# A change to a kernel

A Trainium2 kernel in raw Bass. Each change is traced through the code before it is run; then its result is given, and at the end why.

## The inputs

From the reference program:

~~~python
D_MODEL = 1024
BATCH = 1
SEQ = 512
DEPTH = 2
DEC_BATCH = 1
DEC_SEQ = 256
PAST_LEN = 128
GRID_W = 64
HEAD_DIM = 64
ROPE_THETA = 10000.0
NORM_EPS = 1e-6
Q_BLOCK = 128
A_Q_HEADS = 4
A_KV_HEADS = 2
CONV_CH = 256
CONV_WIDTH = 31
C_Q_HEADS = 4
C_KV_HEADS = 2
WINDOW = 128
GLA_HEADS = 4
GLA_DK = 64
GLA_DV = 64
GLA_RANK = 16
GLA_TAU = 16.0
GLA_CHUNK = 64
N_BRANCH = 4
BRANCH_W = 256
N_EXPERTS = 16
EXPERT_FF = 1024
EC_CAPACITY = 2
PLE_DIM = 256
A_COLS = (A_Q_HEADS + 2 * A_KV_HEADS) * HEAD_DIM
B_COLS = 2 * CONV_CH
C_COLS = (C_Q_HEADS + 2 * C_KV_HEADS) * HEAD_DIM
D_COLS = GLA_HEADS * (2 * GLA_DK + 2 * GLA_DV) + 2 * GLA_RANK
G_COLS = N_BRANCH * D_MODEL
IN_COLS = A_COLS + B_COLS + C_COLS + D_COLS + G_COLS
kernel_name = 'hybrid_parallel_encoder_ec_moe'
F32 = jnp.float32
~~~

The reference program's inputs, by name, type and shape:

~~~text
x_prompt: float32 [1, 512, 1024]
x_sample: float32 [1, 256, 1024]
p_prompt: float32 [2, 1, 512, 256]
p_sample: float32 [2, 1, 256, 256]
norm_mix: float32 [2, 1024]
w_in: float32 [2, 1024, 6688]
qk_norm: float32 [2, 2, 64]
sink_logit: float32 [2, 4]
conv_dw: float32 [2, 31, 256]
conv_dw_b: float32 [2, 256]
conv_ln_g: float32 [2, 256]
conv_ln_b: float32 [2, 256]
gla_w2: float32 [2, 2, 16, 256]
gla_b2: float32 [2, 2, 256]
gla_norm: float32 [2, 64]
w_branch: float32 [2, 4, 256, 1024]
w_out: float32 [2, 1024, 1024]
norm_ffn: float32 [2, 1024]
w_router: float32 [2, 1024, 16]
w_gate_e: float32 [2, 16, 1024, 1024]
w_up_e: float32 [2, 16, 1024, 1024]
w_down_e: float32 [2, 16, 1024, 1024]
norm_ple: float32 [2, 1024]
w_ple_gate: float32 [2, 1024, 1024]
w_ple_proj: float32 [2, 256, 1024]
norm_final: float32 [1024]
~~~

## The kernel

This version passes the check below. Parts that the changes do not touch are left out, as marked.

~~~python
from contextlib import ExitStack
import concourse.bass as bass
from concourse import mybir
import numpy as np
F32 = mybir.dt.float32
F32R = mybir.dt.float32r
I32 = mybir.dt.int32
U32 = mybir.dt.uint32
ALU = mybir.AluOpType
ACT = mybir.ActivationFunctionType
AX = mybir.AxisListType
DEPTH, D, SEQ, DEC = 2, 1024, 512, 256
TOK = SEQ + DEC
NT = TOK // 128
GROUPS = [(0, SEQ // 128), (SEQ // 128, NT)]
TILE_GROUP = [GROUPS[0]] * (SEQ // 128) + [GROUPS[1]] * (DEC // 128)
KT = D // 128
HD = 64
EPS = 1e-6
UC = 2592
IN_COLS = UC + 4 * D
# ... lines 22 to 24 left out
NE, CAPP, CAPS = 16, 2 * SEQ // 16, 2 * DEC // 16
CAP = CAPP + CAPS
# ... lines 27 to 37 left out
S_P = S_E + ES * NE
# ... lines 39 to 41 left out
LAND = [(R_E[j] + ES * NE // RING + (j < 8)) * 16 for j in range(RING)]
RAW, SPLIT = 8, 4
NF, FRAW, FSPLIT = NB * D // 128, 3, 2
F_ROPE, F_Z, F_ATT, F_CONV, F_GLA, F_SCAN, F_GLB, F_TAIL = 0, 5, 7, 16, 18, 24, 25, 31
NTAP = 8
F_UNITS = [n for n in range(48) if n >= 16 or n % 4 == 0]
T_N0, T_G, T_P, T_N1 = 0, 12, 24, 30
# ... lines 49 to 55 stand in the diff
AD_P, ADPL = 12, 24
K_ID = 0
K_WM = 128
K_CUM = K_WM + 384
K_IND = K_CUM + 6 * 128
K_GM = K_IND + 2
# ... lines 62 to 69 stand in the diff
    c[:, K_WM + 256:K_WM + 384] = np.where(i[None, :] <= i[:, None], 0, -1e30)
    same = (i[:, None] // 64) == (i[None, :] // 64)
    j, q = i[:, None], i[None, :]
# ... lines 73 to 77 left out
    for n, m in enumerate(mats):
        c[:, K_CUM + n * 128:K_CUM + (n + 1) * 128] = np.asarray(m, np.float32) / 16
# ... lines 80 to 85 left out
    def tables(pos, dim):
        inv = np.float32(10000.0) ** (-np.arange(0, dim, 2, dtype=np.float32) / np.float32(dim))
        a = pos.astype(np.float32)[:, None] * inv[None, :]
        return np.cos(a), np.sin(a)
    s = np.arange(SEQ)
# ... lines 91 to 93 left out
    ca = np.concatenate([rc, rc, cc, cc], 1)
    sa = np.concatenate([-rs, rs, -cs, cs], 1)
    cp = np.concatenate([tc, tc], 1)
    sp = np.concatenate([-ts, ts], 1)
# ... lines 98 to 100 left out
def build(nc, x_p, x_s, p_p, p_s, norm_mix, w_in, qk_norm, sink, conv_w, conv_b, ln_g, ln_b, gla_w2, gla_b2,
          gla_norm, w_branch, w_out, norm_ffn, w_router, w_gate, w_up, w_down, norm_ple, w_pg, w_pp,
          norm_final, consts, y_p, y_s):
    ctx = ExitStack()
    with ctx:
        def sb(name, shape, dt=F32):
            return ctx.enter_context(nc.sbuf_tensor(name, shape, dt))
        def sem(name):
            return ctx.enter_context(nc.semaphore(name))
        x_d = nc.dram_tensor("x_res", [TOK, D], F32).ap()
        g_d = nc.dram_tensor("gate_logits", [NF, 128, TOK], F32).ap()
        h2_d = nc.dram_tensor("h2_rows", [TOK, D], F32).ap()
        cst = sb("cst", [128, K_N])
# ... lines 114 to 122 left out
        wr = sb("wr", [128, KT, NE])
# ... lines 124 to 141 left out
        M0 = U0 + (NT * UC * 4 + 31) // 32 * 32
        MIX = 45568
        END = M0 + MIX + TOK * 4
        fence = sb("fence", [128, (END - base) // 4])
        assert nc.sbuf_base <= nc.sbuf_usable_end
        def at(name, shape, off, dt=F32):
            return nc.alloc_sbuf_tensor_at(name, shape, dt, offset=off)
        raw = [at(f"raw{i}", [128, 1024], R0 + i * 4096) for i in range(RAW)]
        raw += [at(f"raw{RAW + i}", [128, 1024], H0 + i * 4096) for i in range(RING - RAW)]
        hT = [at(f"hT{n}", [128, KT, TOK], H0 + n * KT * TOK * 4, F32R) for n in range(2)]
        merged = at("merged", [128, KT, TOK], H0 + KT * TOK * 4)
        u = at("u", [128, NT, UC], U0)
        rows = at("rows", [128, NT, D], U0)
        gain = at("gain", [128, D], U0 + NT * D * 4)
        pp = at("pp", [128, NT, D], U0 + (NT * D + D) * 4)
        xnb = at("xnb", [128, 2, D], U0 + (2 * NT * D + D) * 4)
        prow = at("prow", [128, NT, PLE], U0 + (2 * NT * D + D) * 4)
        h2b = pp
        h2t = [raw[4 + n][:].rearrange("p (k n) -> p k n", n=128) for n in range(4)]
        gsig = at("gsig", [128, NT, 512], M0 + 4 * 8192)
        whi = [at(f"whi{n}", [128, 1024], M0 + n * 4096, F32R) for n in range(SPLIT)]
        wlo = [at(f"wlo{n}", [128, 1024], M0 + (SPLIT + n) * 4096, F32R) for n in range(SPLIT)]
        oT = [at(f"oT{n}", [128, 2, TOK], M0 + 4 * 8192 + n * 2 * TOK * 4, F32R) for n in range(2)]
        ur = at("ur", [128, NT, UC], U0, F32R)
        ublk = u[:, :, 0:2048].rearrange("p t (b h n) -> p t b h n", h=2, n=256)
        urblk = ur[:, :, 0:2048].rearrange("p t (b h n) -> p t b h n", h=2, n=256)
        gates0 = at("gates0", [128, NB, NT, 128], M0 + 4 * 8192)
        gates = (gates0, u[:, :, 2048:2560].rearrange("p t (i n) -> p i t n", n=128))
        fhi = [at(f"fhi{n}", [128, KT, 128], R0 + (4 + 2 * n) * 4096, F32R) for n in range(FSPLIT)]
        flo = [at(f"flo{n}", [128, KT, 128], R0 + (5 + 2 * n) * 4096, F32R) for n in range(FSPLIT)]
        fout = [raw[3][:, 0:TOK], at("fout1", [128, TOK], M0 + MIX)[:]]
        e_at = [H0 + 4 * 4096, H0 + 2 * KT * TOK * 4]
        def moe(name, shape, dt=F32):
            n = 4
            for v in shape[1:]:
                n *= v
            off = e_at[0]
            e_at[0] = (off + n + 31) // 32 * 32
            assert e_at[0] <= e_at[1]
            return at(name, shape, off, dt)
        xe = moe("xe", [CAP, D])
        xeT = [moe(f"xeT{n}", [128, KT, CAP], F32R) for n in range(2)]
# ... lines 184 to 189 stand in the diff
        lsm = moe("lsm", [128, NT])
        scores = moe("scores", [64 + NE, DEC])
        upper = moe("upper", [NE, 2, CAPP])
# ... lines 193 to 200 stand in the diff
        top = moe("top", [64 + NE, CAPP])
        topi = moe("topi", [64 + NE, CAPP], U32)
        m_at = [M0]
        def mix(name, shape, dt=F32):
# ... lines 205 to 209 left out
            assert m_at[0] <= M0 + MIX, name
            return at(name, shape, off, dt)
# ... lines 212 to 251 left out
        m_at[0] = M0
        la = at("la", [128, NT, 512], M0 + 4 * 8192)
# ... lines 254 to 258 left out
        BOTH = m_at[0] - M0
# ... lines 260 to 262 left out
        w3 = at("w3", [98, 512], M0 + BOTH, F32R)
        assert m_at[0] <= M0 + 4 * 8192
        PS = ctx.enter_context(nc.psum_tensor("PS", [128, 8, 512], F32))
# ... lines 266 to 270 left out
        s_used = sem("s_used")
        s_xin = [sem(f"s_xin{i}") for i in range(NT)]
# ... lines 273 to 283 left out
        s_tlo = sem("s_tlo")
        s_acc = sem("s_acc")
        s_ea = sem("s_ea")
# ... lines 287 to 339 left out
        s_ga = sem("s_ga")
        s_sil = sem("s_sil")
        s_hid = sem("s_hid")
# ... lines 343 to 349 stand in the diff
        w_out_f = w_out.rearrange("l k n -> (l k) n")
        wg_f = w_gate.rearrange("l e k n -> (l e k) n")
        wu_f = w_up.rearrange("l e k n -> (l e k) n")
# ... lines 353 to 364 left out
        def branch_bank(k):
            kind, m = T_UNITS[k]
            return PS[:, (4, 3, 5)[m] if kind == "D" else 3, :].rearrange("p (k n) -> p k n", n=256)
# ... lines 368 to 377 left out
        P_DVE, P_ACT = 3, 9
        def pp_bank(n):
            return (1, 4, 5)[n % 3]
# ... lines 381 to 387 stand in the diff
            return {F_Z + 1: 2, F_CONV + 1: 4}.get(f, 6)
        def gate_evicted(l, f):
# ... lines 390 to 392 left out
        def wait_alone(eng, sem_, value):
            value = eng.to_reg(value)
            eng.wait_ge(s_cst, 16)
            eng.wait_ge(sem_, value)
        def accumulated(eng, chunks, step_, t):
            if t < NT - 1:
                eng.wait_ge(s_acc, chunks * (NT - 1) + (t + 1))
            else:
                eng.wait_ge(s_used, step_ + (1 + SPLIT))
        @block.sync
        def _(sp):
            def fetch(j, src, r0, nk, c0, n):
                sp.dma_start(cols(raw[j], nk, n),
                             src[bass.ds(r0, nk * 128), :][:, bass.ds(c0, n)].rearrange("(k p) n -> p k n", p=128)
# ... lines 407 to 410 left out
            def load_x(t, l=0):
                src = x_d[t * 128:(t + 1) * 128, :]
                if l == 0:
                    src = x_p[0, t * 128:(t + 1) * 128, :] if t < 4 else x_s[0, (t - 4) * 128:(t - 3) * 128, :]
                sp.dma_start(rows[:, t, :], src).then_inc(s_xin[t], 16)
            load_x(0)
            sp.dma_start(gain[:], norm_mix[0:1, :].broadcast_to([128, D])).then_inc(s_id, 16)
            sp.dma_start(cst[:, 0:128], consts[:, 0:128]).then_inc(s_id, 16)
            for l in range(DEPTH):
                for ck in range(NCH):
                    for j in range(4):
                        load(l * SPL + ck * 4 + j, ck % 2 * 4 + j, w_in_f, l * D + j * 256, 2, ck * CW, CW)
                        if l == 0 and ck == 0 and j == 0:
                            load_x(1)
                    if l == 0 and ck == 0:
                        for t in range(2, NT):
                            load_x(t)
                        sp.dma_start(cst[:, 128:K_N], consts[:, 128:K_N]).then_inc(s_cst, 16)
                def load_gate(f):
# ... lines 430 to 433 left out
                    sp.dma_start(raw[f % FRAW][:].rearrange("p (k n) -> p k n", n=128),
                                 w_in_f[bass.ds(l * D, D), UC + f % NB * D + f // NB * 128:UC + f % NB * D + f // NB * 128 + 128]
                                 .rearrange("(k p) n -> p k n", p=128)).then_inc(s_fraw[f % FRAW], 16)
                def load_branch(g):
                    sp.wait_ge(s_lo, l * SPL + (S_G + g + 1))
                    sp.dma_start(raw[g][:].rearrange("p (k n) -> p k n", n=128),
                                 w_br_f[bass.ds(l * (NB * 256), NB * 256), g * 128:(g + 1) * 128]
# ... lines 441 to 469 left out
                for g in range(2, 10):
                    if g < 8:
                        load_gates(g)
                    if g >= 2:
                        j = g - 2
                        load(l * SPL + (S_O + j), j, w_out_f, l * D + (j % 4) * 256, 2, (j // 4) * 512, 512)
# ... lines 476 to 480 left out
                for n, (src, t0, nt) in enumerate(((p_p, 0, 4), (p_s, 4, 2))):
                    sp.dma_start(prow[:, t0:t0 + nt, :],
                                 src.rearrange("l a s d -> (l a s) d")[bass.ds(l * (nt * 128), nt * 128), :]
                                 .rearrange("(t p) d -> p t d", p=128)).then_inc(s_pin, 16)
# ... lines 485 to 488 left out
                def expert(e, s):
                    if s < 16:
                        fetch(s % RING, (wg_f, wu_f)[s // 4 % 2], l * (NE * D) + e * D + s % 4 * 256, 2, s // 8 * 512, 512)
                    else:
                        j = s - 16
                        fetch(s % RING, wd_f, l * (NE * FF) + e * FF + (j // 4 * 512 + j % 2 * 256), 2, j // 2 % 2 * 512, 512)
# ... lines 495 to 504 left out
                store_row(NT - 1)
                for s in range(1, 4):
# ... lines 507 to 515 stand in the diff
                with sp.Fori(0, NE - 1) as e:
# ... lines 517 to 528 stand in the diff
                sp.dma_start(dst, rows[:, t, :]).then_inc(s_yo, 16)
            sp.wait_ge(s_yo, 16 * NT)
        @block.gpsimd
        def _(pool):
            def wait(s, value):
                if isinstance(value, int):
                    pool.wait_ge(s, value)
                else:
                    wait_alone(pool, s, value)
            def load_gain(row):
                pool.dma_start(gain[:], row.broadcast_to([128, D])).then_inc(s_gain, 16)
            def store_x(ed):
                for t in range(NT):
                    wait(s_ed, ed + (t + 1))
                    pool.dma_start(x_d[t * 128:(t + 1) * 128, :], rows[:, t, :]).then_inc(s_xst[t], 16)
            def stored(n):
                for t in range(NT):
                    wait(s_xst[t], n * 16)
# ... lines 547 to 551 left out
            for l in range(DEPTH):
                wait(s_ea, l * AAPL + 6 + 6)
                for k in range(2):
                    src = qk_norm.rearrange("l k d -> l (k d)")[bass.ds(l, 1), k * HD:(k + 1) * HD]
                    for h in ((0, 1, 2, 3) if k == 0 else (4, 5)):
                        pool.dma_start(gqk[:, h, :], src.broadcast_to([128, HD])).then_inc(s_small, 16)
                pool.dma_start(sink_b[:], sink[bass.ds(l, 1), :].broadcast_to([128, 4])).then_inc(s_small, 16)
                pool.dma_start(cw[:], conv_w.rearrange("l c w -> (l c) w")[bass.ds(l * 256, 256), :]
                               .rearrange("(h p) w -> p h w", p=128)).then_inc(s_small, 16)
                pool.dma_start(cb[:], conv_b.rearrange("l (c o) -> (l c) o", o=1)[bass.ds(l * 256, 256), :]
                               .rearrange("(h p) o -> p (h o)", p=128), allow_slow_non_contiguous=True).then_inc(s_small, 16)
                pool.dma_start(lng[:], ln_g[bass.ds(l, 1), :].broadcast_to([128, 256])).then_inc(s_small, 16)
                pool.dma_start(lnb[:], ln_b[bass.ds(l, 1), :].broadcast_to([128, 256])).then_inc(s_small, 16)
                pool.dma_start(gng[:], gla_norm[bass.ds(l, 1), :].broadcast_to([128, HD])).then_inc(s_small, 16)
                for k in range(3):
                    for n in range(2):
                        pool.dma_start(w2b[32 * k + 16 * n:32 * k + 16 * n + 16, 256 * n:256 * n + 256],
                                       gla_w2.rearrange("l n r c -> (l n r) c")[bass.ds(l * 32 + n * 16, 16), :]
                                       ).then_inc(s_small, 16)
                pool.dma_start(w2b[96:98, :], gla_b2.rearrange("l n c -> l (n c)")[bass.ds(l, 1), :]
                               .broadcast_to([2, 512])).then_inc(s_small, 16)
                pool.dma_start(wr[:], w_router.rearrange("l k n -> (l k) n")[bass.ds(l * D, D), :]
                               .rearrange("(k p) n -> p k n", p=128)).then_inc(s_small, 16)
                NSM = 20 * 16
                wait(s_small, l * NSM + NSM)
                wait(s_cst, 16)
                nc.gpsimd.tensor_scalar(gqk[:, 4:6, :], gqk[:, 4:6, :], 8.0, None, ALU.mult)
                nc.gpsimd.tensor_scalar(gng[:], gng[:], 8.0, None, ALU.mult).then_inc(s_smallx, 1)
                wait(s_ea, l * AAPL + 36 + 6)
                for t in range(NT):
# ... lines 582 to 593 left out
                    if t >= 2:
                        wait(s_tC, l * NT + t - 1)
                    nc.gpsimd.tensor_tensor(rC[:, t % 2], twice(c1), twice(c2), ALU.add)
                    pool.drain().then_inc(s_rC, 1)
                wait(s_tA, l * NT + NT)
                wait(s_tC, l * NT + NT)
                nc.gpsimd.memset(zT[:], 0.0).then_inc(s_zpad, 1)
                wait(s_ob, l * NT + NT)
# ... lines 602 to 605 left out
                for g in range(8):
                    G = gates[g % 2]
                    wait(s_gm[0], l * 8 + g + 1)
                    wait(s_gm[1], l * 8 + g + 1)
                    nc.gpsimd.tensor_tensor(G[:, 0], G[:, 0], G[:, 1], ALU.add).then_inc(s_ga1, 1)
                    pool.drain()
                    wait(s_gm[2], l * 8 + g + 1)
                    nc.gpsimd.tensor_tensor(G[:, 0], G[:, 0], G[:, 2], ALU.add).then_inc(s_ga2, 1)
                    pool.drain()
                    wait(s_gm[3], l * 8 + g + 1)
                    nc.gpsimd.tensor_tensor(merged[:, g, :].rearrange("p (t n) -> p t n", n=128), G[:, 0], G[:, 3],
                                            ALU.add).then_inc(s_mg, 1)
                wait(s_mg, l * 8 + 8)
                wait(s_used, l * SPL + (S_O + SPLIT))
                load_gain(norm_ffn[bass.ds(l, 1), :])
                store_x(l * ADPL + 6 + 6)
                wait(s_xn, l * 18 + 12)
                load_gain(norm_ple[bass.ds(l, 1), :])
                nc.gpsimd.memset(scores[:], -1.0).then_inc(s_scz, 1)
                stored(l * 2 + 1)
                for t in range(NT):
                    wait(s_h2[t], l * 16 + 16)
# ... lines 628 to 646 stand in the diff
                    store_x(l * ADPL + AD_P + 6 + 6)
                else:
                    load_gain(norm_final.rearrange("(a d) -> a d", a=1))
        @block.scalar
        def _(act):
            A = nc.scalar.activation
            act.drain().then_inc(s_thi, 2)
            act.drain().then_inc(s_ea, 6)
# ... lines 655 to 674 left out
            def mean_square(t):
                A(xnb[:, t % 2, :], rows[:, t, :], ACT.Square, scale=1.0 / 32, accum_out=ms[:, t:t + 1])
# ... lines 677 to 695 left out
            def u_out(l, ck, t):
# ... lines 697 to 707 left out
                A(u[:, t, ck * CW:(ck + 1) * CW], PS[:, t, 0:CW], ACT.Copy).then_inc(s_ea, 1)
            warm(ACT.Sqrt)
            for t in range(2):
                act.wait_ge(s_xin[t], 16)
# ... lines 712 to 718 left out
            for t in range(2, 3):
                act.wait_ge(s_xin[t], 16)
                norm_square(0, T_N0, t)
                root(t)
            act.wait_ge(s_xin[3], 16)
            norm_square(0, T_N0, 3)
            root(3)
            for l in range(DEPTH):
                norm_hi(l, T_N0, 2)
                if l == 0:
                    act.wait_ge(s_xin[4], 16)
# ... lines 730 to 732 left out
                if l == 0:
                    act.wait_ge(s_xin[5], 16)
# ... lines 735 to 922 left out
                def p_out(n):
                    p_done(act, l, n)
                    act.wait_ge(s_h2[n % 6], l * 16 + 16)
                    A(pp[:, n % 6, n // 6 * 512:n // 6 * 512 + 512], PS[:, pp_bank(n), :], ACT.Copy).then_inc(s_pp1, 1)
# ... lines 927 to 931 left out
                    p_out(n)
                for c in range(2):
# ... lines 934 to 940 stand in the diff
                        if s in (3, 11):
                            c = s // 8
                            act.wait_ge(s_used, done)
                            A(sil[:, c * 512:(c + 1) * 512], PS[0:CAP, c, :], ACT.Silu).then_inc(s_sil, 1)
                        if s == 11:
# ... lines 946 to 966 stand in the diff
                    norm_hi(l, T_N2, t)
                    if t + 2 < NT:
                        act.wait_ge(s_xin[t + 2], (2 * l + 3) * 16)
                        norm_square(l, T_N2, t + 2)
                        root(t + 2)
                def gate(c, t):
# ... lines 973 to 975 left out
                    A(gsig[:, t, :], PS[:, t, :], ACT.Sigmoid).then_inc(s_ea, 1)
# ... lines 977 to 986 left out
                last = l == DEPTH - 1
                def squared(t):
                    act.wait_ge(s_ed, l * ADPL + (AD_P + 6 + t + 1 + 6))
                    if last:
# ... lines 991 to 998 left out
                if last:
# ... lines 1000 to 1019 left out
        def _(dve):
            V = nc.vector
            dve.drain().then_inc(s_lo, RAW)
            dve.drain().then_inc(s_tlo, 2)
# ... lines 1024 to 1032 left out
            def t_lo(j, dst, src, hi_part):
                dve.wait_ge(s_thi, j + 1 + 2)
                V.tensor_tensor(dst, src, hi_part.bitcast(F32), ALU.subtract).then_inc(s_tlo, 1)
# ... lines 1036 to 1073 left out
            for l in range(DEPTH):
# ... lines 1075 to 1079 left out
                for ck in range(NCH):
                    for n in range(4 if ck else 0):
                        lo(l * SPL + ck * 4 + n, (ck % 2) * 4 + n, 2 * CW)
                    if ck == 1:
                        dve.wait_ge(s_ea, l * AAPL + 6 + 6)
# ... lines 1085 to 1100 left out
                dve.wait_ge(s_ea, l * AAPL + 36 + 6)
# ... lines 1102 to 1145 left out
                def tap(n):
                    k, c = n // 2, n % 2
                    z = zT[:, c, k:k + AW]
                    if k == 0:
                        V.tensor_scalar(zacc[:, c, :], z, cw[:, c, 0:1], cb[:, c:c + 1], ALU.mult,
                                        ALU.add).then_inc(s_conv, 1)
                    else:
                        dve.wait_ge(s_conv, l * (2 * CONVW) + n - 1)
                        V.scalar_tensor_tensor(zacc[:, c, :], z, cw[:, c, k:k + 1], zacc[:, c, :], ALU.mult,
                                               ALU.add).then_inc(s_conv, 1)
                for k in range(NTAP):
                    tap(k)
                for n in range(51):
                    if n < 48:
# ... lines 1160 to 1164 left out
                        else:
# ... lines 1166 to 1172 left out
                            if h == 3:
                                dve.drain()
                                V.tensor_tensor(sk[:, 4 * t:4 * t + 4], nm[:, n - 3:n + 1], sink_b[:],
                                                ALU.add).then_inc(s_sk, 1)
# ... lines 1177 to 1214 left out
                for t in range(NT):
# ... lines 1216 to 1222 left out
                    V.tensor_tensor(zn[:, t % 2, :], zn[:, t % 2, :], lnb[:], ALU.add).then_inc(s_zn, 1)
# ... lines 1224 to 1292 left out
                for n in range(NT + 1):
# ... lines 1294 to 1321 left out
                    if n >= 1:
                        V.tensor_tensor(osq[:], u[:, m, QD:QD + 256], u[:, m, QD:QD + 256], ALU.mult)
                        dve.drain()
                        V.tensor_reduce(oss[:, m, :], heads(osq[:]), AX.X, ALU.add)
# ... lines 1326 to 1355 left out
                def out_evac(c, t):
                    accumulated(dve, l * CPL + (C_O + c), l * SPL + (S_O + 4 * c + 3), t)
                    if c == 0:
                        dve.wait_ge(s_xin[t], (2 * l + 2) * 16)
                    r = rows[:, t, c * 512:(c + 1) * 512]
                    V.tensor_tensor(r, r, PS[:, t, :], ALU.add).then_inc(s_ed, 1)
                def o_lo(j):
                    lo(l * SPL + (S_O + j), j, 1024 if j < 8 else 512)
# ... lines 1364 to 1370 stand in the diff
                p_lo(l, 1)
                o_lo(6)
                p_lo(l, 2)
# ... lines 1374 to 1387 left out
                for n in range(P_DVE):
                    p_out(n)
                dve.wait_ge(s_rt, l * NT + NT)
                pr = PS[:, 0, 0:NT * NE].rearrange("p (t e) -> p t e", e=NE)
                V.tensor_reduce(lmx[:], pr, AX.X, ALU.max)
                dve.drain()
                V.tensor_tensor(lg[:], pr, bc(lmx[:], NE), ALU.subtract).then_inc(s_lm, 1)
                dve.wait_ge(s_le, l + 1)
                V.tensor_reduce(lsm[:], lg[:], AX.X, ALU.add)
# ... lines 1397 to 1399 left out
                V.tensor_tensor(lg[:], lg[:], bc(lmx[:], NE), ALU.mult).then_inc(s_af, 1)
                dve.wait_ge(s_aft, l + 1)
                dve.wait_ge(s_scz, l + 1)
                for h in range(2):
                    V.tensor_copy(scores[32 * h:32 * h + NE, :], PS[0:NE, 3, h * DEC:(h + 1) * DEC])
                V.tensor_copy(scores[64:64 + NE, :], PS[0:NE, 2, 0:DEC])
# ... lines 1406 to 1414 left out
                V.tensor_copy(upper[:, 1, :], top[32:32 + NE, ::-1])
                V.tensor_scalar(upper[:, 0, :], topi[32:32 + NE, ::-1], float(DEC), None, ALU.add)
                V.tensor_copy(lower[:], topi[0:NE, :])
                V.tensor_scalar(pick[:, 0, CAPP:CAP], topi[64:64 + NE, 0:CAPS], float(SEQ), None, ALU.add)
                V.tensor_copy(pick[:, 1, CAPP:CAP], top[64:64 + NE, 0:CAPS])
                dve.drain()
                V.tensor_tensor(first[:], top[0:NE, :], upper[:, 1, :], ALU.is_ge)
                V.tensor_tensor(pick[:, 1, 0:CAPP], top[0:NE, :], upper[:, 1, :], ALU.max)
                V.tensor_copy(pick[:, 0, 0:CAPP], upper[:, 0, :])
                dve.drain()
                V.copy_predicated(pick[:, 0, 0:CAPP], first[:].bitcast(I32), lower[:])
                dve.drain().then_inc(s_pick, 1)
# ... lines 1427 to 1433 stand in the diff
                for c in range(2):
                    k = slice(4 * c, 4 * c + 4)
# ... lines 1436 to 1442 stand in the diff
                            c = s // 8
                            dve.wait_ge(s_used, l * SPL + e * ES + (S_E + s + 1 + SPLIT))
                            dve.wait_ge(s_sil, l * 32 + e * 2 + (c + 1))
                            h = sil[:, c * 512:(c + 1) * 512]
                            V.tensor_tensor(h, h, PS[0:CAP, 2 + c, :], ALU.mult).then_inc(s_hid, 1)
                        if s == 11:
# ... lines 1449 to 1459 stand in the diff
                    norm_lo(l, T_N2, t)
                    if t + 2 < NT:
                        norm_out(l, 2, t + 2)
                def gated(c, t):
                    dve.wait_ge(s_ea, l * AAPL + (AA_P + 6 * c + t + 1 + 6))
                    if 6 * c + t >= P_DVE:
                        dve.wait_ge(s_pp1, l * P_ACT + 6 * c + t - P_DVE + 1)
                    V.tensor_tensor(gsig[:, t, :], gsig[:, t, :], pp[:, t, c * 512:(c + 1) * 512], ALU.mult)
                    dve.drain()
                    r = rows[:, t, c * 512:(c + 1) * 512]
                    V.tensor_tensor(r, r, gsig[:, t, :], ALU.add).then_inc(s_ed, 1)
# ... lines 1471 to 1478 left out
                last = l == DEPTH - 1
                def next_norm(t):
                    if last:
                        normalise(DEPTH * 3, DEPTH * 18, t, rows[:, t, :])
# ... lines 1483 to 1488 left out
                if last:
# ... lines 1490 to 1504 left out
        def _(pe):
# ... lines 1506 to 1508 left out
            def transposes(j, b, blocks, free, np_=128, w=128):
                sm_, v = free
                pe.wait_ge(sm_, v)
                for n, x in enumerate(blocks):
                    m = nc.tensor.transpose(PS[:, 6 + b, n * np_:(n + 1) * np_], x, ident[0:np_, 0:np_])
                m.then_inc(s_tp, 1)
            def norm_t(l, n, j0, t, src, plain=False):
                pe.wait_ge(s_xn, l * 18 + (n * 6 + t + 1))
                for c in range(2):
# ... lines 1518 to 1520 left out
                    else:
                        free = (s_tlo, l * TLL + lo_count(j - 2) + 2)
# ... lines 1523 to 1563 left out
            for l in range(DEPTH):
# ... lines 1565 to 1574 left out
                pe.wait_ge(s_ea, l * AAPL + 36 + 6)
# ... lines 1576 to 1654 left out
                def branch_transposes(k):
                    if k < 9:
                        pe.wait_ge(s_tlo, l * TLL + (T_G + k + 2))
# ... lines 1658 to 1788 left out
                for g in range(8):
                    pe.wait_ge(s_lo, l * SPL + (S_G + g + 1 + RAW))
                    w = [x[g % SPLIT][:].rearrange("p (k n) -> p k n", n=128) for x in (whi, wlo)]
                    for i in range(NB):
                        if g >= 1:
                            pe.wait_ge(s_gm[i], l * 8 + g)
                        elif i < 3:
                            pe.wait_ge(s_tlo, l * TLL + (T_G + (9, 11, 12)[i] + 2))
# ... lines 1797 to 1803 left out
                def p_t(t):
                    transposes(None, t % 2, [prow[:, t, k * 128:(k + 1) * 128] for k in range(2)],
                               (s_tlo, l * TLL + lo_count(T_P + t - 2) + 2))
                def p_product(n):
                    c, t = n // 6, n % 6
                    if n in (0, 6):
                        pe.wait_ge(s_lo, l * SPL + (S_PP + 2 * c + 2 + RAW))
# ... lines 1811 to 1817 stand in the diff
                    for k in range(2):
                        m = product(PS[:, pp_bank(n), :], (oT[0][:, k, s], oT[1][:, k, s]),
                                    (whi[2 * c + k][:, 0:512], wlo[2 * c + k][:, 0:512]), k == 0, k == 1)
# ... lines 1821 to 1827 stand in the diff
                         release)
                def out_tile(t):
                    for j in range(5, 8):
                        out_step(j, [t], t == NT - 1)
                def router(t):
                    pe.wait_ge(s_thi, l * TPL + (T_N1 + 2 * t + 2 + 2))
                    for k in range(KT):
                        mm = nc.tensor.matmul(PS[:, 0, t * NE:(t + 1) * NE], h2t[t % 4][:, k, :],
# ... lines 1836 to 1838 left out
                    norm_t(l, 1, T_N1, t, h2b[:, t, :], True)
                for j in range(5):
                    if j < 4:
# ... lines 1842 to 1848 stand in the diff
                        p_t(j)
                p_t(5)
                out_tile(0)
# ... lines 1852 to 1857 left out
                pe.wait_ge(s_tlo, l * TLL + lo_count(T_P + 5) + 2)
# ... lines 1859 to 1866 left out
                for t in range(NT):
                    b, o = (3, t) if t < 4 else (2, t - 4)
                    mm = nc.tensor.transpose(PS[0:NE, b, o * 128:(o + 1) * 128], lg[:, t, :], ident)
# ... lines 1870 to 1872 left out
                wait_alone(pe, s_pick, l + 1)
                for n in range(2):
                    mm = nc.tensor.transpose(PS[0:CAP, 0, n * NE:(n + 1) * NE], pick[:, n, :], ident[0:NE, 0:NE])
# ... lines 1876 to 1882 stand in the diff
                               (s_thi, l * TPL + (T_E + c - 1 + 2)), CAP)
                def expert_steps(e, s0, n, bank, x, k0, first, last):
                    for j in range(n):
                        pe.wait_ge(s_lo, l * SPL + e * ES + (S_E + s0 + j + 1 + RAW))
                        w = [cols(x_[(s0 + j) % SPLIT], 2, 512) for x_ in (whi, wlo)]
                        for k in range(2):
                            kk = k0 + 2 * j + k
                            m = product(PS[0:CAP, bank, :], (x[0][:, kk, :], x[1][:, kk, :]), (w[0][:, k, :], w[1][:, k, :]),
# ... lines 1891 to 1897 stand in the diff
                        expert_steps(e, 8 * c, 4, c, xeT, 0, True, True)
                        if c == 1:
                            pe.wait_ge(s_hid, l * 32 + e * 2 + 1)
                            transposes(None, 0, [sil[:, k * 128:(k + 1) * 128] for k in range(4)], (s_tlo, tl), CAP)
                        expert_steps(e, 8 * c + 4, 4, 2 + c, xeT, 0, True, True)
                    pe.wait_ge(s_tlo, tl + 1)
                    expert_steps(e, 16, 2, 4, hidT, 0, True, False)
# ... lines 1905 to 1918 stand in the diff
                    pe.wait_ge(*normed(l, T_N2, t))
                    chunk(l * SPL + S_P, 512, g_free(0), [t], t == NT - 1)
                    if t + 2 < NT:
                        norm_t(l, 2, T_N2, t + 2, xnb[:, t % 2, :])
# ... lines 1923 to 1939 left out
def kernel(**inputs):
# ... lines 1941 to 1944 left out
    for name in _NAMES:
        a = np.asarray(inputs[name])
        if name == "conv_dw":
            a = a.transpose(0, 2, 1)
        arrays[f"in_{name}"] = np.ascontiguousarray(a)
# ... lines 1950 to 1952 left out
    for n, s in (("out_prompt", SEQ), ("out_sample", DEC)):
        args.append(nc.dram_tensor(n, [1, s, D], F32, kind="ExternalOutput").ap())
# ... lines 1955 to 1957 left out
~~~

## The check

Each version is built for the chip and then run in the instruction-level simulator with its race detector on. The run must end, and the outputs must be finite and agree with the reference within bounds. A version can fail by a data race, a semaphore race, a deadlock, NaN or inf, wrong values, a read of memory that it has not written, or a refusal by the build. The simulator fills memory that was never written with NaN and refuses most reads of bytes that still belong to an earlier tile.

## Change 1, to the kernel above

~~~diff
--- before.py
+++ after.py
@@ -49,7 +49,7 @@
 T_UNITS = [("AB", 0), ("AB", 1), ("C", 0), ("AB", 2), ("AB", 3), ("C", 1), ("AB", 4), ("AB", 5), ("C", 2),
            ("D", 0), ("D", 1), ("D", 2)]
 T_E = T_N1 + 12
-T_N2 = T_E + 4 * NE + 2
+T_N2 = T_E + 4 * NE
 TPL = T_N2 + 12
 C_O, C_P, CPL = 6, 8, 10
 AA_P, AAPL = 36, 48
@@ -62,8 +62,12 @@
 K_RA = K_GM + 512
 K_RC = K_RA + 2 * 4 * HD
 K_N = K_RC + 2 * 4 * HD
+NBK = 2
+K_TOK = K_N
+K_ALL = K_TOK + NBK * 128
 def shape_constants():
-    c = np.zeros((128, K_N), np.float32)
+    c = np.zeros((128, K_ALL), np.float32)
+    c[:, K_TOK:K_ALL] = np.arange(NBK * 128)
     i = np.arange(128)
     c[:, K_ID:K_ID + 128] = np.eye(128)
     c[:, K_WM:K_WM + 128] = np.where(i[None, :] >= i[:, None], 0, -1e30)
@@ -184,6 +188,8 @@
         sil = moe("sil", [CAP, FF])
         hidT = [moe(f"hidT{n}", [128, KT, CAP], F32R) for n in range(2)]
         ye = moe("ye", [CAP, D])
+        token = moe("token", [CAP, NBK * 128])
+        hot = moe("hot", [CAP, NBK * 128])
         e_at[:] = [M0 + 4 * 8192 + NT * 512 * 4, END]
         lg = moe("lg", [128, NT, NE])
         lmx = moe("lmx", [128, NT])
@@ -193,8 +199,9 @@
         lower = moe("lower", [NE, CAPP])
         first = moe("first", [NE, CAPP])
         pick = moe("pick", [NE, 2, CAP])
-        idxT = moe("idxT", [CAP, NE + 1], U32)
+        idxT = moe("idxT", [CAP, NE], U32)
         gateT = moe("gateT", [CAP, NE])
+        idx_l = moe("idx_l", [CAP, 1])
         idx_g = moe("idx_g", [CAP, 1], U32)
         idx_s = moe("idx_s", [CAP, 1], U32)
         e_at[:] = [U0 + (2 * NT * D + 3 * D) * 4, M0]
@@ -343,7 +350,7 @@
         s_y = sem("s_y")
         s_sca = sem("s_sca")
         s_pin = sem("s_pin")
-        s_ppm, s_pp0, s_pp1 = sem("s_ppm"), sem("s_pp0"), sem("s_pp1")
+        s_unit, s_taken, s_pp1 = sem("s_unit"), sem("s_taken"), sem("s_pp1")
         s_yo = sem("s_yo")
         w_in_f = w_in.rearrange("l k n -> (l k) n")
         w_br_f = w_branch.rearrange("l b k n -> (l b k) n")
@@ -381,7 +388,7 @@
         def p_done(eng, l, n):
             c, t = n // 6, n % 6
             if t < NT - 1:
-                eng.wait_ge(s_ppm, (2 * l + c) * (NT - 1) + t + 1)
+                eng.wait_ge(s_unit, l * (2 * (NT - 1) + 2 * NBK) + c * (NT - 1) + t + 1)
             else:
                 eng.wait_ge(s_used, l * SPL + S_PP + 2 * c + 2 + SPLIT)
         def gate_bank(f):
@@ -507,9 +514,10 @@
                     sp.wait_ge(s_lo, l * SPL + (S_PP + s + 1 + RAW))
                     expert(0, s)
                 sp.wait_ge(s_rt, l * NT + NT)
+                sp.dma_start(token[:], consts[0:CAP, K_TOK:K_ALL]).then_inc(s_pin, 16)
                 for s in range(4, RAW):
                     expert(0, s)
-                sp.wait_ge(s_ga, l * (17 * 16) + 16)
+                sp.wait_ge(s_ga, l * (16 * 16) + 16)
                 for s in range(RING, ES):
                     sp.wait_ge(s_lo, l * SPL + (S_E + s - RING + 1 + RAW))
                     expert(0, s)
@@ -517,12 +525,21 @@
                     for s in range(ES):
                         sp.wait_ge(s_lo, l * SPL + e * ES + (S_E + ES + s - RING + 1 + RAW))
                         expert(e + 1, s)
-                for j in range(8):
+                def load_pg(j):
                     sp.wait_ge(s_lo, l * SPL + (S_P + j - RING + 1 + RAW))
                     fetch(j, wpg_f, l * D + j % 4 * 256, 2, j // 4 * 512, 512)
+                def reload(t):
+                    sp.dma_start(rows[:, t, :], x_d[t * 128:(t + 1) * 128, :]).then_inc(s_xin[t], 16)
+                for j in range(4):
+                    load_pg(j)
+                sp.wait_ge(s_sca, l * 256 + 240)
+                for t in range(NBK):
+                    reload(t)
+                for j in range(4, 8):
+                    load_pg(j)
                 sp.wait_ge(s_sca, l * 256 + 256)
-                for t in range(NT):
-                    sp.dma_start(rows[:, t, :], x_d[t * 128:(t + 1) * 128, :]).then_inc(s_xin[t], 16)
+                for t in range(NBK, NT):
+                    reload(t)
             for t in range(NT):
                 sp.wait_ge(s_xn, DEPTH * 18 + t + 1)
                 dst = y_p[0, t * 128:(t + 1) * 128, :] if t < 4 else y_s[0, (t - 4) * 128:(t - 3) * 128, :]
@@ -628,19 +645,27 @@
                 wait(s_idx, l + 1)
                 pool.indirect_dma_start(out=xe[:], out_offset=None, in_=h2_d,
                                         in_offset=bass.IndirectOffsetOnAxis(ap=idxT[:, 0:1], axis=0)).then_inc(s_ga, 16)
-                with pool.Fori(0, NE) as e:
+                def add_rows(e):
+                    wait(s_y, l * 32 + e * 2 + 2)
+                    pool.indirect_dma_start(out=x_d, out_offset=bass.IndirectOffsetOnAxis(ap=idx_s[:, 0:1], axis=0),
+                                            in_=ye[:], in_offset=None, compute_op=ALU.add).then_inc(s_sca, 16)
+                with pool.Fori(0, NE - 1) as e:
                     nc.gpsimd.tensor_copy(idx_s[:], idxT[:, bass.ds(e, 1)])
                     wait(s_tp, l * TPL + e * 4 + (T_E + 2))
-                    wait(s_ga, l * (17 * 16) + e * 16 + 16)
+                    wait(s_ga, l * (16 * 16) + e * 16 + 16)
                     nc.gpsimd.tensor_copy(idx_g[:], idxT[:, bass.ds(e + 1, 1)])
                     pool.drain()
                     pool.indirect_dma_start(out=xe[:], out_offset=None, in_=h2_d,
                                             in_offset=bass.IndirectOffsetOnAxis(ap=idx_g[:, 0:1], axis=0)
                                             ).then_inc(s_ga, 16)
-                    wait(s_y, l * 32 + e * 2 + 2)
-                    pool.indirect_dma_start(out=x_d, out_offset=bass.IndirectOffsetOnAxis(ap=idx_s[:, 0:1], axis=0),
-                                            in_=ye[:], in_offset=None, compute_op=ALU.add).then_inc(s_sca, 16)
+                    add_rows(e)
                     wait(s_sca, l * 256 + e * 16 + 16)
+                nc.gpsimd.tensor_copy(idx_s[:], idxT[:, NE - 1:NE])
+                pool.drain()
+                for t in range(NBK):
+                    wait(s_xin[t], (2 * l + 3) * 16)
+                add_rows(NE - 1)
+                wait(s_sca, l * 256 + 256)
                 wait(s_xn, l * 18 + 18)
                 if l < DEPTH - 1:
                     load_gain(norm_mix[l + 1:l + 2, :])
@@ -934,7 +959,7 @@
                     t_hi(l * TPL + (T_E + c), xeT[0][:, 4 * c:4 * c + 4, :], tbank(c, 4, CAP))
                 e_hi(2)
                 e_hi(3)
-                with act.Fori(0, NE) as e:
+                def expert_act(e, last):
                     for s in range(ES):
                         done = l * SPL + e * ES + (S_E + s + 1 + SPLIT)
                         j = l * TPL + e * 4 + (T_E + 2)
@@ -946,21 +971,24 @@
                             t_hi(j, hidT[0][:, 0:4, :], tbank(0, 4, CAP))
                         if s == 17:
                             t_hi(j + 1, hidT[0][:, 4:8, :], tbank(1, 4, CAP))
-                        if s == 19:
+                        if s == 19 and not last:
                             t_hi(j + 2, xeT[0][:, 0:4, :], tbank(0, 4, CAP))
-                        if s == 21:
+                        if s == 21 and not last:
                             t_hi(j + 3, xeT[0][:, 4:8, :], tbank(1, 4, CAP))
                         if s in (21, 23):
                             c = (s - 21) // 2
                             wait_alone(act, s_used, done)
                             A(ye[:, c * 512:(c + 1) * 512], PS[0:CAP, 4 + c, :], ACT.Copy,
-                              scale=gateT[:, bass.ds(e, 1)]).then_inc(s_y, 1)
+                              scale=gateT[:, NE - 1:NE] if last else gateT[:, bass.ds(e, 1)]).then_inc(s_y, 1)
                         n = (s + 4) % RING
                         hi_part(l * SPL + e * ES + (S_E + s + 4), n, 1024,
                                 l * LAND[n] + e * 32 + (R_E[n] * 16 + 16 + (s + 4) // RING * 16))
+                with act.Fori(0, NE - 1) as e:
+                    expert_act(e, False)
+                expert_act(NE - 1, True)
                 warm(ACT.Sqrt)
-                for t in range(2):
-                    act.wait_ge(s_xin[t], (2 * l + 3) * 16)
+                for t in range(NBK):
+                    act.wait_ge(s_taken, l * (P_DVE + NBK) + P_DVE + t + 1)
                     norm_square(l, T_N2, t)
                     root(t)
                 for t in range(NT):
@@ -1364,7 +1392,7 @@
                 def p_out(n):
                     p_done(dve, l, n)
                     dve.wait_ge(s_h2[n], l * 16 + 16)
-                    V.tensor_copy(pp[:, n, 0:512], PS[:, pp_bank(n), :]).then_inc(s_pp0, 1)
+                    V.tensor_copy(pp[:, n, 0:512], PS[:, pp_bank(n), :]).then_inc(s_taken, 1)
                 o_lo(4)
                 o_lo(5)
                 p_lo(l, 0)
@@ -1427,7 +1455,7 @@
                 dve.wait_ge(s_pickt, l + 1)
                 V.tensor_copy(idxT[:, 0:NE], PS[0:CAP, 0, 0:NE])
                 dve.drain().then_inc(s_idx, 1)
-                V.tensor_copy(idxT[:, NE:NE + 1], PS[0:CAP, 0, 0:1])
+                V.tensor_copy(idx_l[:], PS[0:CAP, 0, NE - 1:NE])
                 V.tensor_copy(gateT[:], PS[0:CAP, 0, NE:2 * NE])
                 for n in range(2):
                     lo(l * SPL + (S_E + n), n, 1024, RING)
@@ -1436,7 +1464,14 @@
                     t_lo(l * TPL + (T_E + c), xeT[1][:, k, :], tbank(c, 4, CAP), xeT[0][:, k, :])
                 for n in range(2, 4):
                     lo(l * SPL + (S_E + n), n, 1024, RING)
-                with dve.Fori(0, NE) as e:
+                def add_back(t):
+                    dve.wait_ge(s_xin[t], (2 * l + 3) * 16)
+                    for c in range(2):
+                        dve.wait_ge(s_unit, l * (2 * (NT - 1) + 2 * NBK) + 2 * (NT - 1) + 2 * t + c + 1)
+                        r = rows[:, t, c * 512:(c + 1) * 512]
+                        m = V.tensor_tensor(r, r, PS[:, 2 * t + c, :], ALU.add)
+                    m.then_inc(s_taken, 1)
+                def expert_dve(e, last):
                     for s in range(ES):
                         j = l * TPL + e * 4 + (T_E + 2)
                         if s in (7, 15):
@@ -1449,11 +1484,21 @@
                             t_lo(j, hidT[1][:, 0:4, :], tbank(0, 4, CAP), hidT[0][:, 0:4, :])
                         if s == 17:
                             t_lo(j + 1, hidT[1][:, 4:8, :], tbank(1, 4, CAP), hidT[0][:, 4:8, :])
-                        if s == 19:
+                        if s == 19 and not last:
                             t_lo(j + 2, xeT[1][:, 0:4, :], tbank(0, 4, CAP), xeT[0][:, 0:4, :])
-                        if s == 21:
+                        if s == 12 and last:
+                            dve.wait_ge(s_pin, l * 48 + 48)
+                            V.tensor_scalar(hot[:], token[:], idx_l[:, 0:1], None, ALU.is_equal)
+                        if s == 21 and not last:
                             t_lo(j + 3, xeT[1][:, 4:8, :], tbank(1, 4, CAP), xeT[0][:, 4:8, :])
+                        if s == 23 and last:
+                            add_back(0)
                         lo(l * SPL + e * ES + (S_E + s + 4), s + 4, 1024, RING)
+                with dve.Fori(0, NE - 1) as e:
+                    expert_dve(e, False)
+                expert_dve(NE - 1, True)
+                for t in range(1, NBK):
+                    add_back(t)
                 norm_out(l, 2, 0)
                 norm_out(l, 2, 1)
                 for t in range(NT):
@@ -1811,7 +1856,7 @@
                     if n < 3:
                         pe.wait_ge(s_ed, l * ADPL + (6 + pp_bank(n) + 1 + 6))
                     elif n < 3 + P_DVE:
-                        pe.wait_ge(s_pp0, l * P_DVE + n - 3 + 1)
+                        pe.wait_ge(s_taken, l * (P_DVE + NBK) + n - 3 + 1)
                     else:
                         pe.wait_ge(s_pp1, l * P_ACT + n - 3 - P_DVE + 1)
                     s = slice(t * 128, (t + 1) * 128)
@@ -1821,7 +1866,7 @@
                         if t == NT - 1:
                             m.then_inc(s_used, 1)
                     if t < NT - 1:
-                        m.then_inc(s_ppm, 1)
+                        m.then_inc(s_unit, 1)
                 def out_step(j, tiles, release):
                     step(l * SPL + (S_O + j), j % 4, 512, 2 * (j % 4), tiles, j % 4 == 0, j % 4 == 3,
                          (lambda t: (s_gm[t // 2], l * 8 + 8)) if j < 4 else (lambda t: (s_ed, l * ADPL + (t + 1 + 6))),
@@ -1842,7 +1887,7 @@
                         pe.wait_ge(s_ml, l * 8 + (2 * j + 2))
                     out_step(j, range(NT), True)
                     if j == 1:
-                        pe.wait_ge(s_pin, l * 32 + 32)
+                        pe.wait_ge(s_pin, l * 48 + 32)
                         pe.wait_ge(s_gm[3], l * 8 + 8)
                         p_t(0)
                     if j >= 1:
@@ -1876,7 +1921,7 @@
                 mm.then_inc(s_pickt, 1)
                 for n in range(8, 12):
                     p_product(n)
-                pe.wait_ge(s_ga, l * (17 * 16) + 16)
+                pe.wait_ge(s_ga, l * (16 * 16) + 16)
                 pe.wait_ge(s_idx, l + 1)
                 for c in range(2):
                     transposes(None, c, [xe[:, k * 128:(k + 1) * 128] for k in range(4 * c, 4 * c + 4)],
@@ -1891,7 +1936,7 @@
                                         first and j == 0 and k == 0, last and j == n - 1 and k == 1)
                         m.then_inc(s_used, 1)
                 pe.wait_ge(s_pp1, l * P_ACT + P_ACT)
-                with pe.Fori(0, NE) as e:
+                def expert_pe(e, last):
                     tl = l * TLL + e * 4 + (T_E - 12 + 2 + 2)
                     pe.wait_ge(s_tlo, tl)
                     for c in range(2):
@@ -1905,14 +1950,28 @@
                     pe.wait_ge(s_hid, l * 32 + e * 2 + 2)
                     transposes(None, 1, [sil[:, k * 128:(k + 1) * 128] for k in range(4, 8)], (s_tlo, tl), CAP)
                     expert_steps(e, 18, 2, 5, hidT, 0, True, False)
-                    pe.wait_ge(s_ga, l * (17 * 16) + e * 16 + 32)
-                    transposes(None, 0, [xe[:, k * 128:(k + 1) * 128] for k in range(4)], (s_tlo, tl + 1), CAP)
+                    if not last:
+                        pe.wait_ge(s_ga, l * (16 * 16) + e * 16 + 32)
+                        transposes(None, 0, [xe[:, k * 128:(k + 1) * 128] for k in range(4)], (s_tlo, tl + 1), CAP)
                     pe.wait_ge(s_tlo, tl + 2)
                     expert_steps(e, 20, 2, 4, hidT, 4, False, True)
-                    transposes(None, 1, [xe[:, k * 128:(k + 1) * 128] for k in range(4, 8)], (s_tlo, tl + 2), CAP)
+                    if not last:
+                        transposes(None, 1, [xe[:, k * 128:(k + 1) * 128] for k in range(4, 8)], (s_tlo, tl + 2), CAP)
                     expert_steps(e, 22, 2, 5, hidT, 4, False, True)
+                with pe.Fori(0, NE - 1) as e:
+                    expert_pe(e, False)
+                expert_pe(NE - 1, True)
+                def back(t, c):
+                    pe.wait_ge(s_y, l * 32 + 30 + c + 1)
+                    nc.tensor.matmul(PS[:, 2 * t + c, :], hot[:, t * 128:(t + 1) * 128], ye[:, c * 512:(c + 1) * 512],
+                                     start=True, stop=True).then_inc(s_unit, 1)
+                for t in range(NBK):
+                    for c in range(2):
+                        back(t, c)
                 def g_free(c):
-                    return lambda t: (s_ea, l * AAPL + (AA_P + 6 * (c - 1) + t + 1 + 6))
+                    if c == 0:
+                        return lambda t: (s_taken, l * (P_DVE + NBK) + P_DVE + min(t // 2 + 1, NBK))
+                    return lambda t: (s_ea, l * AAPL + (AA_P + t + 1 + 6))
                 for t in range(2):
                     norm_t(l, 2, T_N2, t, xnb[:, t, :])
                 for t in range(NT):
~~~

### Trace

1. Hunks in order.
   - `T_N2` drops by 2.
   - Constants gain token numbers 0..255 (`K_TOK`, `K_ALL`).
   - `token` and `hot` [96, 256] are new. `idxT` narrows to 16 columns and `idx_l` is new.
   - `s_ppm` becomes `s_unit`, with layer period 2*5+4 = 14. `s_pp0` becomes `s_taken`, with period 3+2 = 5.
   - SP loads `token` on `s_pin`, reloads rows 0 and 1 at `s_sca` 240 and rows 2..5 at 256. The `s_ga` period becomes 256.
   - Pool runs 15 looped experts, and expert 15 afterwards without a gather.
   - ACT, DVE and PE loops are peeled, with `last` guards.
   - DVE builds `hot` and runs `add_back`. PE runs `back` into banks 0..3. `g_free(0)` now waits on `s_taken`.

2. Space in the `xe` region: it runs from H0+16384 to H0+2*8*768*4 = H0+49152.
   - `xe` 16384..20480, `xeT` pair ..26624, `sil` ..30720, `hidT` pair ..36864, `ye` 36864..40960, `token` ..41984, `hot` ..43008. It fits.
   - Second region: M0+45056 to M0+48640, 3584 bytes. `lg` 384, `lmx` 32, `lsm` 32, `scores` 1024, `upper` 512, `lower` 256, `first` 256, `pick` 768, `idxT` 64, `gateT` 64, and three index columns at 32 each make 3488. It fits with 96 bytes left.

3. Transpose counts. Do the two dropped transposes match?
   - Start: 2 for expert 0. Each of 15 looped experts: 2 hidden plus 2 for the next. Last: 2.
   - Total 2+60+2 = 64 = 4*NE, which is `T_N2 = T_E + 4 * NE`.
   - ACT `t_hi` j+2 and j+3, DVE `t_lo` j+2 and j+3 and the PE transposes all carry `not last`. The counts agree.

4. Gather count: one before the loop, 15 inside, 16 in all. In the loop's last trip, e=14, PE waits for 14*16+32 = 256, which is the full count. `l * (16 * 16)` agrees at all printed places.

5. `token` load: SP waits `s_rt` at `l * NT + NT` first. The bytes lie in `merged`/`hT[1]`, read by the out steps, and PE issued those before the last router. The Trainium skill states that matmuls complete in program order, so those reads are over. `s_pin` gets 2+1 increments of 16 per layer. PE waits for `l * 48 + 32`, DVE for `l * 48 + 48`, and in layer 1 the next prow loads follow the token load by a long chain. Closed.

6. `hot`: `idx_l` is the fp32 index in row 15, read from bank 0 after `s_pickt`. Expert 15 holds 64 prompt indices in 0..511 and 32 sample ones at 512 or more. Comparison with 0..255 marks exactly the tokens of tiles 0 and 1.
   - Is `idx_l` visible at s=12? The waits on `s_used` at s=7 follow PE waits on later `s_lo` values, which DVE posted after that copy, so the chain goes round through PE.
   - Does PE see `hot`? It is written before the s=12 `lo` increment, on a strict FIFO engine. PE's step 16 waits for that increment, long before `back`.

7. `back`: `hot` [96, 128] is the stationary operand, `ye` [96, 512] the moving one, and the output is a full bank with start and stop. It gives tile rows times the selected outputs, in fp32. The wait is `s_y` 31 then 32. The final values per layer are 32, so it is exact.
   - Are banks 0..3 free? Banks 0 and 1 were read by Silu and 2 and 3 by the hidden multiply. PE passed `s_hid` at +2, which follows both.

8. `add_back(0)` at s=23 stands before `lo` of step 27. Can it deadlock? It needs `s_unit` 12, so PE must finish step 23. That needs `lo` of step 23, posted at s=19. ACT's `ye` copy at s=23 needs only step 23 used. SP reaches `reload(0)` after four `load_pg`, whose waits reach S_P+3-12+1, already posted. `s_sca` 240 needs experts 0..14. No cycle is present.

9. `x_d`: rows 0 and 1 are read after 15 scatters. Pool waits for `s_xin[0]` and `s_xin[1]` at (2l+3)*16 before `add_rows(NE - 1)`. Rows 2..5 are read after 256. The read of tiles 0 and 1 and the scatter are thus ordered, and each contribution is counted once.

10. `g_free(0)`: t=0,1 wait for `add_back(0)`, t=2,3 for `add_back(1)`. For banks 4 and 5, PE itself waited for both `s_y` in `back`. Closed.

11. The removed ordering. Formerly all six rows were reloaded after `s_sca` 256, so every step of the third norm followed the last scatter's read of `ye`. Who now keeps the bytes of `ye` until the scatter ends?
   - `hT[1]` starts at H0+24576 with 3072 bytes per k. `ye` at 36864..40960 is offset 12288..16384, which is k=4 whole and the first 1024 bytes of k=5.
   - Third-norm tile 0 writes its 128 columns of each k: offsets 12288..12800 and 15360..15872. These are `ye` columns 0..127 and 768..895, partitions 0..95.

12. The route to that write: `add_back(0)` needs `s_xin[0]` and `s_unit`, and increments `s_taken`. ACT waits for `s_taken` and does `norm_square(l, T_N2, 0)`. DVE does `norm_out(l, 2, 0)`, then PE `norm_t` on `s_xn`, ACT `norm_hi`, DVE `norm_lo(l, T_N2, 0)`.
   - The first waits that imply `s_sca` 256 are on `s_xin[t + 2]`, and in the ACT loop that stands after `norm_hi` of tile 0. On DVE `norm_out(l, 2, t + 2)` likewise follows `norm_lo` of tile 0. PE does tiles 0 and 1 before anything later.
   - Pool's `wait(s_sca, l * 256 + 256)` holds only Pool, and its next wait is on `s_xn`, which it does not gate.
   - The scatter reads `ye` by DMA after `s_y` 32 and `s_xin`. Its only completion is `s_sca` 256, so nothing printed orders it with DVE's write.
   - The bodies of `norm_lo` and `chunk` are left out. That they use `hT` follows from `hT` being the only [128, KT, TOK] hi/lo pair for a 1024-deep product over all tokens.

13. Does `token` or `hot` suffer likewise? `hot` lies in k=5 and 6 of `hT[1]`, but DVE waits for all four `s_unit` before the norm, so those reads are done. `xe` and `idx_s` are unaffected.

14. Weighing: counts, banks, space and arithmetic hold. The fault is the lost wait: the last scatter may still read `ye` while the third norm's low part overwrites it through `hT[1]`. The race detector is expected to report this unordered pair in layer 0, before any value comparison. The remaining doubt is a wait in the left-out norm helpers.

Verdict before the run: it fails with a data race (chance of passing: 17 in 100).

### Result

The version failed with a data race.

~~~text
RaceCondition: Single-core race (core 0)
WRITE(ye_94) without proper synchronization with prior op READ(ye_94) that updates s_sca to 240, but this WRITE only waited on s_sca >= 224. The prior op is SDMA packets on SWDGE queue 0 (qPoolDynamic) engines 0,1,2,3,4,5,6,7,8,9,10,11,12,13,14,15 (#58 on engine 0).
Prior Instruction I-1430 :  PL DMACopy out=[dt.float32@x_res_set:[[1024, 768], [1, 1024]]] in=[dt.float32@ye_94_set:[[1024, 96], [1, 1024]], dt.uint32@idx_s_109_set:[[1, 96], [1, 1]], R[Pool_last_index_1428]] queue=qPoolDynamic mode=Copy oob_is_err=True cce_op=AluOpType.add single_packet=False ant_dge_precooked=False  update:S[s_sca]+=16
Current Instruction I-3082 : ACT Activation wait:S[s_used]>=R[Activation_val_430_3078] out=[dt.float32@ye_94_set:[[1024, 96], [1, 512]]] in=[dt.float32@PS_set+2048:[[4096, 96], [1, 512]], 0, dt.float32@gateT_106_set+15:[[16, 96], [1, 1]], 0] func=ActivationFunctionType.Copy  update:S[s_y]++1
~~~

## Trying a fix

ACT's copy of expert 15 (`gateT` column 15) writes `ye` while scatter 14, which brings `s_sca` to 240, may still read it; only 224 is implied. Formerly Pool waited for 240 and issued the seventeenth gather, PE waited for its `s_ga` before step 20, and ACT's `s_used` wait carried that on. `if not last:` around PE's `s_ga` wait, with the gather gone, cut the route. The copy must wait for `l * 256 + 240`; ACT's line covers both halves. Steps 11 and 12 name a second gap of the same kind: DVE's `norm_lo` of tile 0 likely overwrites `ye` through `hT[1]` before scatter 15 brings `s_sca` to 256. DVE needs that count before its first `norm_lo`.

~~~diff
--- before.py
+++ after.py
@@ -978,4 +978,6 @@
                         if s in (21, 23):
                             c = (s - 21) // 2
+                            if last:
+                                act.wait_ge(s_sca, l * 256 + 240)
                             wait_alone(act, s_used, done)
                             A(ye[:, c * 512:(c + 1) * 512], PS[0:CAP, 4 + c, :], ACT.Copy,
@@ -1502,4 +1504,5 @@
                 norm_out(l, 2, 0)
                 norm_out(l, 2, 1)
+                dve.wait_ge(s_sca, l * 256 + 256)
                 for t in range(NT):
                     norm_lo(l, T_N2, t)
~~~

Both writers of `ye` now wait for the scatter that reads it. Scatter 14 needs only `s_y` 30, and scatter 15 needs `s_y` 32 and the reloads of rows 0 and 1, all reached before DVE's new wait, so no cycle appears. Each later scatter is issued after Pool's wait on the earlier count, so no semaphore race is added. Counts and space are unchanged. The remaining risk is another overlap in left-out norm helpers; passing is likely. Chance of passing: 80 in 100.

The patched version passed the check.

The run confirms that the patch cures the reported pair; it was not run on a chip. The DVE line, never tested alone, guesses at left-out norm bodies, and gives up the overlap of the last scatter with tile 0's `norm_lo`; both `norm_out` calls stand before it. "Scatter 14 needs only `s_y` 30" leaves out that its trip also waits on `s_tp` and `s_ga` 240, and follows `s_sca` 224. In layer 0's counts, `s_y` 30 already implies all three, because PE's wait for `s_ga` 256 in expert 14 comes before it, so the finding of no cycle stands.

## Why change 1 failed

The rule comes from the message and the code: a compute engine may rewrite a buffer only after the DMA that reads it is known to have completed, in this kernel by a direct wait or through other waits. Before the change the prefetch for the next trip carried that order indirectly; no printed ACT line waited on `s_sca` itself. A chip is exposed too: the Trainium skill says that the full completion increment is the ordering an author has for a DMA. Whether the data there would come out wrong was not tested.

The trace in hindsight. The forecast of failure was right, but it named another pair than the reported one. Step 14 expected "the last scatter may still read `ye` while the third norm's low part overwrites it"; the reported pair is an earlier one. Step 4 counted the gathers, and step 3 concluded "The counts agree", but neither asked what PE's dropped `s_ga` wait had ordered. Step 8 noted that ACT's copy at s=23 "needs only step 23 used", which is the gap itself, but looked only for a deadlock. Step 13 is false in "`hot` lies in k=5 and 6": its offset in `hT[1]` is 17408..18432, inside k=5 (15360..18432).

The overlap of steps 11 and 12 recounts correctly and is likely a second fault, resting on left-out norm bodies. No run shows it: the first failure came before it, and the patched version already holds DVE until `s_sca` 256.

To carry over. When a change drops a wait, as here with the prefetch of a peeled last trip, list every buffer reuse that the wait ordered indirectly, and find for each the wait, direct or through other engines, that now orders it.
